# A change to a kernel

A Trainium2 kernel in raw Bass. Each change is traced through the code before it is run; then its result is given, and at the end why.

## The inputs

From the reference program:

~~~python
D_MODEL = 1024
BATCH = 1
SEQ = 256
DEPTH = 1
HEAD_DIM = 64
DIFF_WIDTH = D_MODEL // 2
DIFF_V_DIM = 2 * HEAD_DIM
N_DIFF_HEADS = DIFF_WIDTH // DIFF_V_DIM
MOBA_WIDTH = D_MODEL - DIFF_WIDTH
N_MOBA_HEADS = MOBA_WIDTH // HEAD_DIM
MIX_WIDTH = DIFF_WIDTH + MOBA_WIDTH
DQ_COLS = N_DIFF_HEADS * 2 * HEAD_DIM
DK_COLS = N_DIFF_HEADS * 2 * HEAD_DIM
DV_COLS = N_DIFF_HEADS * DIFF_V_DIM
MQ_COLS = N_MOBA_HEADS * HEAD_DIM
MK_COLS = N_MOBA_HEADS * HEAD_DIM
MV_COLS = N_MOBA_HEADS * HEAD_DIM
IN_WIDTH = DQ_COLS + DK_COLS + DV_COLS + MQ_COLS + MK_COLS + MV_COLS
Q_BLOCK = 128
MOBA_Q_BLOCK = 64
MOBA_BLOCK = 256
MOBA_TOPK = 3
N_BUCKETS = 32
MAX_DISTANCE = 128
N_BIAS_HEADS = N_DIFF_HEADS + N_MOBA_HEADS
N_GROUPS = 4
EXPERTS_PER_GROUP = 8
N_EXPERTS = N_GROUPS * EXPERTS_PER_GROUP
EXPERT_TOPK = 2
EXPERT_FF = D_MODEL // 2
EPS = 1e-6
NEG = -1e30
kernel_name = "hymba_diff_moba_hmoe_block"
_drawn_inputs = setup_inputs
def setup_inputs(seed: int = 0) -> dict:
    key = jax.random.key(seed)
    ks = jax.random.split(key, 24)
    f32 = jnp.float32
    nrm = lambda k, shape, s: jax.random.normal(k, shape, f32) * s
    gain = lambda k, shape: 1.0 + 0.05 * jax.random.normal(k, shape, f32)
    d = D_MODEL
    return {
        "x": nrm(ks[0], (BATCH, SEQ, d), 1.0),
        "c": nrm(ks[1], (BATCH, d), 1.0),
        "w_ada": nrm(ks[2], (DEPTH, d, 6 * d), 0.5 * d ** -0.5),
        "b_ada": nrm(ks[3], (DEPTH, 6 * d), 0.01),
        "pre_mix_gain": gain(ks[4], (DEPTH, d)),
        "post_mix_gain": gain(ks[5], (DEPTH, d)),
        "pre_ffn_gain": gain(ks[6], (DEPTH, d)),
        "post_ffn_gain": gain(ks[7], (DEPTH, d)),
        "w_in": nrm(ks[8], (DEPTH, d, IN_WIDTH), d ** -0.5),
        "lambda_q1": nrm(ks[9], (DEPTH, HEAD_DIM), 0.1),
        "lambda_k1": nrm(ks[10], (DEPTH, HEAD_DIM), 0.1),
        "lambda_q2": nrm(ks[11], (DEPTH, HEAD_DIM), 0.1),
        "lambda_k2": nrm(ks[12], (DEPTH, HEAD_DIM), 0.1),
        "diff_head_gain": gain(ks[13], (DEPTH, DIFF_V_DIM)),
        "w_out": nrm(ks[14], (DEPTH, MIX_WIDTH, d), MIX_WIDTH ** -0.5),
        "rel_bias": nrm(ks[15], (N_BUCKETS, N_BIAS_HEADS), 0.5),
        "w_group": nrm(ks[16], (DEPTH, d, N_GROUPS), d ** -0.5),
        "b_group": nrm(ks[17], (DEPTH, N_GROUPS), 0.01),
        "w_expert": nrm(ks[18], (DEPTH, d, N_EXPERTS), d ** -0.5),
        "b_expert": nrm(ks[19], (DEPTH, N_EXPERTS), 0.01),
        "w_gate": nrm(ks[20], (DEPTH, N_EXPERTS, d, EXPERT_FF), d ** -0.5),
        "w_up": nrm(ks[21], (DEPTH, N_EXPERTS, d, EXPERT_FF), d ** -0.5),
        "w_down": nrm(ks[22], (DEPTH, N_EXPERTS, EXPERT_FF, d), EXPERT_FF ** -0.5),
    }
def setup_inputs(seed=0):
    import zlib
    import numpy as np
    out = dict(_drawn_inputs(seed))
    spreads = {}
    factors = {'post_ffn_gain': 4.15,
     'lambda_q1': 8.0,
     'lambda_k1': 2.767,
     'b_group': 3.262,
     'b_expert': 2.959}
    for name, (base, spread) in spreads.items():
        noise = np.random.default_rng([zlib.crc32(name.encode()), seed]).standard_normal(out[name].shape)
        drawn = base * np.exp(spread * noise) if base else spread * noise
        out[name] = jnp.asarray(drawn.astype(out[name].dtype))
    for name, factor in factors.items():
        out[name] = (out[name] * factor).astype(out[name].dtype)
    return out
~~~

## The kernel

This version passes the check below. Parts that the changes do not touch are left out, as marked.

~~~python
import math
from contextlib import ExitStack
import concourse.bass as bass
from concourse import mybir
P = 128
SEQ, D = 256, 1024
TT = SEQ // P
DC = D // P
HEAD = 64
N_DIFF, N_MOBA = 4, 8
N_BIAS = N_DIFF + N_MOBA
PAIRS = N_DIFF + N_MOBA // 2
N_BUCKETS, MAX_DISTANCE = 32, 128
N_GROUPS, PER_GROUP = 4, 8
N_EXPERTS = N_GROUPS * PER_GROUP
FF = D // 2
FC = FF // P
EPS, NEG = 1e-6, -1e30
# ... lines 19 to 22 left out
UPE = 6
SPLITS = 4
SLOTS = 64
# ... lines 26 to 39 left out
UNIT_AT = {u: n for n, u in enumerate(UNITS)}
ADA_ORDER = [u for u in UNITS if u[0] == "ada"]
# ... lines 42 to 59 left out
def build(nc, x, c, w_ada, b_ada, pre_mix_gain, post_mix_gain, pre_ffn_gain, post_ffn_gain, w_in,
# ... lines 61 to 63 left out
    ALU, ACT, AX = mybir.AluOpType, mybir.ActivationFunctionType, mybir.AxisListType
    ctx = ExitStack()
    with ctx:
        def sb(name, shape, dt=f32, at=ctx):
            return at.enter_context(nc.sbuf_tensor(name, shape, dt))
        def sem(name):
            return ctx.enter_context(nc.semaphore(name))
        W, WL = [], []
        for slot in range(RING):
            with nc.sbuf_tensor(f"W{slot}", [P, UW], f32) as w:
                W.append(w)
            WL.append(sb(f"WL{slot}", [P, UW], f32r))
        X = sb("X", [P, TT, D])
        with nc.sbuf_tensor("Hn", [P, TT, D], f32) as h:
            Hn = h
        HnL = sb("HnL", [P, UW], f32r)
        G2 = sb("G2", [P, D])
        ident = sb("ident", [P, P])
        ones = sb("ones", [P, P])
        ident16 = sb("ident16", [P, P], bf16)
        stack2 = sb("stack2", [P, SLOTS])
        before = sb("before", [P, P])
        slot_no = sb("slot_no", [P, 2 * SLOTS])
        num32 = sb("num32", [P, TT, N_EXPERTS])
        gcols = sb("gcols", [P, DC])
        scol = sb("scol", [P, DC])
        shcol = sb("shcol", [P, DC])
        cS = sb("cS", [P, DC])
        st = sb("st", [P, 64])
        epsb = sb("epsb", [P, 1])
        hgain = sb("hgain", [P, 1])
# ... lines 95 to 114 stand in the diff
        cR, gainR = PT[0:DC, 1, 0:P], PT[0:DC, 1, P:2 * P]
        scaleR, shiftR = PT[0:DC, 1, 2 * P:3 * P], PT[0:DC, 0, 2 * P:3 * P]
# ... lines 117 to 122 stand in the diff
        GU = sb("GU", [P, 2 * FF])
        XT = sb("XT", [P, DC, 2, SLOTS], f32r)
        SG = sb("SG", [P, FC * SLOTS])
        HID = sb("HID", [P, FC, SLOTS])
        HT = sb("HT", [P, FC, 2, SLOTS], f32r)
# ... lines 128 to 134 stand in the diff
        PS = ctx.enter_context(nc.psum_tensor("PS", [P, 8, 512], f32))
        OUT = PS[:, 0:4, :].rearrange("p (t n) f -> p t (n f)", t=TT)
        ACC = PS[:, 4:8, :].rearrange("p (t n) f -> p t (n f)", t=TT)
        line_dram = nc.dram_tensor("line_dram", [N_BIAS, 3 * P], f32).ap()
        unit_in = [sem(f"unit_in{s}") for s in range(RING)]
        spare_in = sem("spare_in")
        ada_used, first_used, win_used = sem("ada_used"), sem("first_used"), sem("win_used")
        first_in = [sem(f"first_in{n}") for n in range(DC)]
        c_mm, gain_mm, gcol_ready, scale_mm, scale_ready, shift_mm, shift_ready, hT_act, hT_dve = (
            sem(n) for n in ("c_mm", "gain_mm", "gcol_ready", "scale_mm", "scale_ready", "shift_mm", "shift_ready", "hT_act", "hT_dve"))
        xT_mm = sem("xT_mm")
        c_in, x_in, ada_b_in, ada_b_rest, pre_gain_in, gain_in, tab_in, lam_in = (
            sem(n) for n in ("c_in", "x_in", "ada_b_in", "ada_b_rest", "pre_gain_in", "gain_in", "tab_in", "lam_in"))
        router_in, hgain_in, line_out, toe_in = (sem(n) for n in ("router_in", "hgain_in", "line_out", "toe_in"))
        mod_zero, rest_zero, consts, table_set, pool_step = (sem(n) for n in ("mod_zero", "rest_zero", "consts", "table_set", "pool_step"))
        c_silu, mod_mm, mod_row = (sem(n) for n in ("c_silu", "mod_mm", "mod_row"))
        stat_sq, stat_std, stat_inv = sem("stat_sq"), sem("stat_std"), sem("stat_inv")
        h_ready, hT_mm, hT_ready = sem("h_ready"), sem("hT_mm"), sem("hT_ready")
        proj_ready, lam_sum, lam_exp, lam_ready = (sem(n) for n in ("proj_ready", "lam_sum", "lam_exp", "lam_ready"))
        score_mm, score_read, negmax, exp_ready, prob_ready = (sem(n) for n in ("score_mm", "score_read", "negmax", "exp_ready", "prob_ready"))
        pt_mm, pt_ready, pv_mm, y_ready = (sem(n) for n in ("pt_mm", "pt_ready", "pv_mm", "y_ready"))
        sq_mm, rms_ready, inv_rms, diag_ready, rms_mm, ydiff_ready = (
# ... lines 157 to 162 stand in the diff
            sem(n) for n in ("onehot_ready", "prep_mm", "gather_mm", "scatT_ready", "xt_ready"))
        gu_read, gt_mm, silu_ready, hid_step, hid_ready = (
            sem(n) for n in ("gu_read", "gt_mm", "silu_ready", "hid_step", "hid_ready"))
        zero_ready, xh_ready, part_ready, rest_ready, h3_ready = (
            sem(n) for n in ("zero_ready", "xh_ready", "part_ready", "rest_ready", "h3_ready"))
        yh_ready, yl_ready, scat_mm = sem("yh_ready"), sem("yl_ready"), sem("scat_mm")
        gu_half, down_half, yh_half, yl_half = sem("gu_half"), sem("down_half"), sem("yh_half"), sem("yl_half")
        cur_ready, pass_shift, final_row, stored = sem("cur_ready"), sem("pass_shift"), sem("final_row"), sem("stored")
        final_scaled = sem("final_scaled")
        gained, warm = sem("gained"), sem("warm")
# ... lines 173 to 194 left out
        def more_passes(eng, most, one_pass, p=1):
# ... lines 196 to 230 left out
        def _(sp):
# ... lines 232 to 260 left out
            def stream(p):
                first = N_EXPERTS * p * UPE
# ... lines 263 to 285 left out
            for part in range(2 * TT):
                t, cols = part // 2, slice(part % 2 * 512, part % 2 * 512 + 512)
# ... lines 288 to 291 left out
        def _(pool):
            def on_all(row, n):
                return bass.AP(row.tensor, row.offset, [[0, P], [1, n]])
# ... lines 295 to 305 left out
            nc.gpsimd.memset(MOD[:, 2 * D:], 0.0).then_inc(rest_zero, 1)
            nc.gpsimd.memset(line[:], NEG).then_inc(pool_step, 1)
            pool.wait_ge(pool_step, 2)
            pool.wait_ge(tab_in, 16)
            spread = buckets()
            for lo, hi, b in spread:
                nc.gpsimd.tensor_scalar(line[:, P - 1 + lo:P + hi], ones[0:N_BIAS, 0:1].to_broadcast([N_BIAS, hi - lo + 1]),
                                        tabT[:, b:b + 1], None, ALU.mult).then_inc(table_set, 1)
            pool.wait_ge(table_set, len(spread))
            pool.dma_start(line_dram, line[:]).then_inc(line_out, 16)
            pool.wait_ge(line_out, 16)
            pool.wait_ge(unit_in[slot_of(UNIT_AT["win", 2, 1])], 16 * uses_of(UNIT_AT["win", 2, 1]))
            pool.dma_start(toe[:], bass.AP(line_dram.tensor, 0, [[1, P], [3 * P, N_BIAS], [1, SEQ]])).then_inc(toe_in, 16)
            pool.wait_ge(unit_in[slot_of(UNIT_AT["win", 3, 1])], 16 * uses_of(UNIT_AT["win", 3, 1]))
            with nc.allow_non_contiguous_dma(reason="router columns"):
                pool.dma_start(gain[:, 1, :], on_all(post_mix_gain, D)).then_inc(gain_in, 16)
                pool.dma_start(gain[:, 2, :], on_all(pre_ffn_gain, D)).then_inc(gain_in, 16)
                pool.dma_start(G2[:], on_all(post_ffn_gain, D)).then_inc(gain_in, 16)
                pool.dma_start(wr[:, :, 0:N_GROUPS], w_group[0].rearrange("(k p) n -> p k n", p=P)).then_inc(router_in, 16)
                pool.dma_start(wr[:, :, N_GROUPS:], w_expert[0].rearrange("(k p) n -> p k n", p=P)).then_inc(router_in, 16)
                pool.dma_start(brow[:, 0:N_GROUPS], b_group).then_inc(router_in, 16)
                pool.dma_start(brow[:, N_GROUPS:], b_expert).then_inc(router_in, 16)
# ... lines 328 to 333 stand in the diff
                                    st[:, 56:56 + n].rearrange("p (n o) -> p n o", o=1).to_broadcast([P, n, P]),
                                    ALU.mult).then_inc(diag_ready, 1)
            pool.wait_ge(gain_in, 48)
            pool.wait_ge(mod_row, 1)
# ... lines 338 to 368 stand in the diff
                        n = experts_before(i, odd, p)
                        pool.wait_ge(prep_mm, n - 1)
                        prepare(i * 2 + odd, odd, i * 2 + (odd + 1 + at), n)
            all_passes(pool, one_pass)
        @block.scalar
        def _(act):
            def broadcast(row, n):
                return bass.AP(row.tensor, row.offset, [[0, P], [1, n]])
# ... lines 377 to 389 left out
            def root_mean(n, source, squares):
                nc.scalar.activation(squares, source, ACT.Square, accum_out=st[:, n:n + 1]).then_inc(stat_sq, 1)
                act.wait_ge(stat_sq, n + 1)
                nc.scalar.activation(st[:, n:n + 1], st[:, n:n + 1], ACT.Sqrt, bias=epsb[:], scale=1.0 / D).then_inc(stat_std, 1)
# ... lines 394 to 402 left out
            for chunk in (0, 2):
# ... lines 404 to 406 left out
                for k in (2 * chunk, 2 * chunk + 1):
                    nc.scalar.activation(hT[:, k, :], PS[:, 4 + chunk, (k % 2) * SEQ:(k % 2 + 1) * SEQ], ACT.Identity,
                                         bias=shcol[:, k:k + 1], scale=scol[:, k:k + 1]).then_inc(hT_act, 1)
# ... lines 410 to 463 left out
            for g in range(N_DIFF, PAIRS):
# ... lines 465 to 469 left out
                if g == 4:
                    act.wait_ge(sq_mm, 1)
                    nc.scalar.activation(st[:, 56:64], PS[:, 7, 0:N_DIFF * TT], ACT.Sqrt, bias=epsb[:],
                                         scale=1.0 / (2 * HEAD)).then_inc(rms_ready, 1)
                part = g - 2
                act.wait_ge(mod_mm, part - 1)
                into = MOD[:, part * D:(part + 1) * D]
                if part == 4:
                    nc.scalar.activation(into, PS[:, 0:2, :].rearrange("p b f -> p (b f)"), ACT.Identity,
                                         bias=ones[:, 0:1]).then_inc(mod_row, 1)
                else:
                    nc.scalar.copy(into, PS[:, 0:2, :].rearrange("p b f -> p (b f)")).then_inc(mod_row, 1)
                outputs(g)
            nc.scalar.activation(st[:, 14:15], epsb[:], ACT.Sqrt).then_inc(warm, 1)
            act.wait_ge(pv_mm, PAIRS)
            act.wait_ge(gained, 3)
            for u in range(SPLITS):
                act.wait_ge(unit_in[ring_slot(0, u)], 16 * uses_of(BASE + u))
                nc.scalar.copy(WH[:, u, :], W[ring_slot(0, u)][:]).then_inc(hi_ready, 1)
            def h2_transposed(t):
                for g in (2 * t, 2 * t + 1):
# ... lines 491 to 513 stand in the diff
                if p:
                    act.wait_ge(scat_mm, N_EXPERTS * p)
                def split_high(i, odd, u):
                    if ahead(i, odd, u, p):
# ... lines 518 to 522 left out
                    source = Hn[:].rearrange("p t f -> p (t f)") if is_spare(i, odd, u, p) else W[ring_slot(odd, u)][:]
                    nc.scalar.copy(WH[:, (UPE * odd + u) % SPLITS, :], source).then_inc(hi_ready, 1)
# ... lines 525 to 552 left out
                def pair(i):
                    for odd in (0, 1):
                        n = experts_before(i, odd, p)
                        turn = turn_in_pass(i, odd)
# ... lines 557 to 590 left out
        def _(dve):
            steps = [0]
            def link(ins):
                steps[0] += 1
                ins.then_inc(dve_step, 1)
                dve.wait_ge(dve_step, steps[0])
# ... lines 597 to 622 left out
            def inverse(n):
                dve.wait_ge(stat_std, n + 1)
                nc.vector.reciprocal(st[:, 48 + n:49 + n], st[:, n:n + 1]).then_inc(stat_inv, 1)
# ... lines 626 to 656 left out
            def scores(g):
# ... lines 658 to 661 left out
                for t, cols, j in ((0, slice(0, P), slice(P - 1, None, -1)), (1, slice(P, 3 * P), slice(2 * P - 1, None, -1))):
                    if g < N_DIFF:
                        bias = toe[:, g:g + 1, j].to_broadcast([P, 2, cols.stop - cols.start])
                    else:
                        h = N_DIFF + 2 * (g - N_DIFF)
                        bias = toe[:, h:h + 2, j]
# ... lines 668 to 707 left out
            nc.vector.reciprocal(st[:, 56:64], st[:, 56:64]).then_inc(inv_rms, 1)
            def scale_diff(half):
                dve.wait_ge(rms_mm, half + 1)
                yd = qkT[:, 2 * half:2 * half + 2, :].rearrange("p h t -> p (h t)")
                nc.vector.scalar_tensor_tensor(yd, yd, hgain[:], PS[:, 7, :], ALU.mult, ALU.mult).then_inc(ydiff_ready, 1)
# ... lines 713 to 716 left out
            probabilities(7)
            scale_diff(1)
            for u in range(SPLITS):
# ... lines 720 to 777 stand in the diff
            link(nc.vector.tensor_scalar(t1, d, 1.0, None, ALU.add))
# ... lines 779 to 802 stand in the diff
                        return
                    n = units_before(i, odd, p, u)
                    dve.wait_ge(hi_ready, n + 1)
                    source, low = W[ring_slot(odd, u)][:], WL[ring_slot(odd, u)][:]
                    if is_spare(i, odd, u, p):
                        source, low = Hn[:].rearrange("p t f -> p (t f)"), HnL[:]
                    nc.vector.tensor_tensor(low, source,
                                            WH[:, (UPE * odd + u) % SPLITS, :].bitcast(f32), ALU.subtract).then_inc(lo_ready, 1)
                def output_low(buf, done):
                    dve.wait_ge(yh_ready, done)
                    nc.vector.scalar_tensor_tensor(YL[:], PS[:, 2:4, :].rearrange("p b f -> p (b f)"), gcol[:, buf:buf + 1],
                                                   YH[:].bitcast(f32), ALU.mult, ALU.subtract).then_inc(yl_ready, 1)
                def last_output(half, done):
                    cols = slice(half * FF, (half + 1) * FF)
# ... lines 817 to 834 left out
                def pair(i):
                    for odd in (0, 1):
                        n = experts_before(i, odd, p)
                        turn = turn_in_pass(i, odd)
# ... lines 839 to 855 left out
            most = most_tokens(dve)
# ... lines 857 to 871 left out
        def _(pe):
# ... lines 873 to 882 left out
            def column(out, rows, gate):
                pe.wait_ge(gate, 16)
                return nc.tensor.matmul(out, rows, ident[0:DC, 0:DC], start=True, stop=True)
            column(PS[:, 0, 0:DC], cR, c_in).then_inc(c_mm, 1)
            column(PS[:, 1, 0:DC], gainR, pre_gain_in).then_inc(gain_mm, 1)
            def transpose_h(t, before_h, bank):
                pe.wait_ge(h_ready, before_h + t + 1)
                for half in range(2):
                    for k in range(4):
                        last = nc.tensor.transpose(PS[:, bank + 2 * t + half, k * P:(k + 1) * P],
                                                   Hn[:, t, (4 * half + k) * P:(4 * half + k + 1) * P], ident[:])
                    last.then_inc(hT_mm, 1)
            def add_rows(out, part, k):
                return nc.tensor.matmul(out, MOD[:, part * D + k * P:part * D + (k + 1) * P], ones[:, 0:1],
                                        start=False, stop=True, skip_group_check=True)
# ... lines 898 to 1051 left out
            def project_out(t, rows, begin, end):
# ... lines 1053 to 1058 left out
                if end:
                    last.then_inc(out_mm, 1)
            pe.wait_ge(ydiff_ready, 2)
            pe.wait_ge(score_read, 2 * PAIRS)
            project_out(1, [0, 1, 2, 3], True, False)
            weigh_values(7)
            pe.wait_ge(mod_row, 4)
# ... lines 1066 to 1089 stand in the diff
            pe.wait_ge(placed, 1)
# ... lines 1091 to 1097 stand in the diff
                        for t in range(TT):
                            for part in range(3):
                                last = nc.tensor.matmul(PS[:, 2, k * SLOTS:(k + 1) * SLOTS], H3[:, part, t, k * P:(k + 1) * P],
                                                        OH[:, buf, t, 0:SLOTS], start=(t == 0 and part == 0),
                                                        stop=(t == TT - 1 and part == 2))
                    last.then_inc(gather_mm, 1)
                def transpose_gate_up(n, blocks=range(2 * FC)):
                    pe.wait_ge(gu_read, n + 1)
                    for q in blocks:
                        last = nc.tensor.matmul(PS[:, 0, q * SLOTS:(q + 1) * SLOTS], GU[:, q * P:(q + 1) * P], stack2[:],
# ... lines 1108 to 1119 stand in the diff
                        pe.wait_ge(ready, n + 1)
                        for t in range(TT):
                            for half in range(2):
                                last = nc.tensor.matmul(PS[:, 4 + 2 * t + half, :], ST[:, buf, t * P:(t + 1) * P],
# ... lines 1124 to 1126 left out
                def unit(n, at, spare, outs):
                    for high in (True, False):
                        pe.wait_ge(hi_ready if high else lo_ready, n + 1)
                        w = WH[:, at % SPLITS, :] if high else (HnL if spare else WL[ring_slot(0, at)])[:]
# ... lines 1131 to 1140 left out
                def last_down(n):
                    pe.wait_ge(hid_ready, n + 1)
                    for half in range(2):
                        for u in (4, 5):
                            for high in (True, False):
                                pe.wait_ge(hi_ready if high else lo_ready, n * UPE + u + 1)
                                w = WH[:, (UPE + u) % SPLITS, :] if high else WL[ring_slot(0, UPE + u)][:]
                                for kk in range(2):
                                    k = 2 * (u - 4) + kk
                                    at = kk * D + half * FF
# ... lines 1151 to 1155 left out
                def last_scatter(n):
                    for half in range(2):
                        for y, ready, part in ((YH, yh_ready, yh_half), (YL, yl_ready, yl_half)):
                            if half == 0:
                                pe.wait_ge(part, p + 1)
                            else:
                                pe.wait_ge(ready, n + 1)
                            for t in range(TT):
                                last = nc.tensor.matmul(PS[:, 4 + 2 * t + half, :], ST[:, 1, t * P:(t + 1) * P],
                                                        y[:, half * FF:(half + 1) * FF],
                                                        start=False, stop=True, skip_group_check=True)
# ... lines 1167 to 1174 stand in the diff
                            k = 4 * (u % 2) + q
                            return (u // 2, XT[:, k, :, :].rearrange("p a s -> p (a s)"),
                                    k == 0 and high, k == DC - 1 and not high)
# ... lines 1178 to 1186 left out
                def pair(i):
                    for odd in (0, 1):
                        n = experts_before(i, odd, p)
                        turn = turn_in_pass(i, odd)
# ... lines 1191 to 1226 left out
~~~

## The check

Each version is built for the chip and then run in the instruction-level simulator with its race detector on. The run must end, and the outputs must be finite and agree with the reference within bounds. A version can fail by a data race, a semaphore race, a deadlock, NaN or inf, wrong values, a read of memory that it has not written, or a refusal by the build. The simulator fills memory that was never written with NaN and refuses most reads of bytes that still belong to an earlier tile.

## Change 1, to the kernel above

~~~diff
--- before.py
+++ after.py
@@ -95,20 +95,27 @@
         wr = sb("wr", [P, DC, N_GROUPS + N_EXPERTS])
         brow = sb("brow", [1, N_GROUPS + N_EXPERTS])
         LE = N_EXPERTS + 1
-        PG = sb("PG", [P, LE, 2, TT])
+        PG = sb("PG", [P, LE, 4, TT])
         posm = PG[:, :, 0, :].rearrange("p e t -> p t e")
-        gates = PG[:, :, 1, :].rearrange("p e t -> p t e")
-        cur = sb("cur", [P, 2, 2, TT])
+        def gates(part):
+            return PG[:, 0:N_EXPERTS, 1 + part, :].rearrange("p e t -> p t e")
+        cur = sb("cur", [P, 2, TT])
+        cur16 = sb("cur16", [P, 2, 3, TT], bf16)
+        gate16 = sb("gate16", [P, TT, N_EXPERTS], bf16)
         maxcnt = sb("maxcnt", [1, 1], i32)
         rt = sb("rt", [P, 10, TT, N_EXPERTS])
         logits = sb("logits", [P, TT, N_GROUPS + N_EXPERTS])
+        row_part = sb("row_part", [P, N_GROUPS + N_EXPERTS])
+        before16 = sb("before16", [P, P], bf16)
+        ones16 = sb("ones16", [P, P], bf16)
+        m16 = sb("m16", [P, TT, N_EXPERTS], bf16)
         early = ExitStack()
         toe = sb("toe", [P, N_BIAS, SEQ], at=early)
         S = sb("S", [P, 2, 2, 3 * P], at=early)
         PT = sb("PT", [P, 2, 3 * P], at=early)
         tabT = sb("tabT", [N_BIAS, N_BUCKETS], at=early)
-        line = sb("line", [N_BIAS, 3 * P], at=early)
         gain = sb("gain", [P, 3, D], at=early)
+        line = gain[0:N_BIAS, 0, 0:3 * P]
         qkT = sb("qkT", [P, 16, SEQ], at=early)
         hT = sb("hT", [P, DC, SEQ], at=early)
         MOD = sb("MOD", [P, 6 * D], at=early)
@@ -117,6 +124,7 @@
         lams = PT[:, 0, 0:4 * HEAD].rearrange("p (n d) -> p n d", n=4)
         early.close()
         sq = MOD[:, 0:D]
+        colR = hT[0:DC, 0, :].rearrange("k (a p) -> k a p", p=P)
         diag = MOD[:, D:2 * D].rearrange("p (n q) -> p n q", n=N_DIFF * TT)
         WH = sb("WH", [P, SPLITS, UW], f32r)
         H3 = sb("H3", [P, 3, TT, D], bf16)
@@ -128,7 +136,6 @@
         YH = sb("YH", [P, D], f32r)
         YL = sb("YL", [P, D], f32r)
         OH = sb("OH", [P, 2, TT, 2 * SLOTS], bf16)
-        OG = sb("OG", [P, 2, TT, 2 * SLOTS])
         ST = sb("ST", [P, 2, SEQ], f32r)
         gcol = sb("gcol", [P, 2])
         junk = W[0][:, 0:D]
@@ -157,6 +164,10 @@
             sem(n) for n in ("sq_mm", "rms_ready", "inv_rms", "diag_ready", "rms_mm", "ydiff_ready"))
         out_mm, x2_ready, logit_mm, dve_step = (sem(n) for n in ("out_mm", "x2_ready", "logit_mm", "dve_step"))
         group_sub, group_exp, pair_sub, pair_exp = (sem(n) for n in ("group_sub", "group_exp", "pair_sub", "pair_exp"))
+        y_sq, y_scaled, stat_sum, col_in, col_mm, red_ready, row_mm, row_ready = (
+            sem(n) for n in ("y_sq", "y_scaled", "stat_sum", "col_in", "col_mm", "red_ready", "row_mm", "row_ready"))
+        cast_ready, h2_ready, first_onehot, gates_ready, pg_filled = (
+            sem(n) for n in ("cast_ready", "h2_ready", "first_onehot", "gates_ready", "pg_filled"))
         routed, pos_mm, placed = (sem(n) for n in ("routed", "pos_mm", "placed"))
         hi_ready, lo_ready, split_used = sem("hi_ready"), sem("lo_ready"), sem("split_used")
         onehot_ready, prep_mm, gather_mm, scatT_ready, xt_ready = (
@@ -328,6 +339,11 @@
             pool.wait_ge(consts, 2)
             nc.gpsimd.tensor_copy(ident16[:], ident[:]).then_inc(consts, 1)
             nc.gpsimd.tensor_tensor(stack2[:], ident[:, 0:SLOTS], ident[:, SLOTS:P], ALU.add).then_inc(consts, 1)
+            nc.gpsimd.tensor_copy(before16[:], before[:]).then_inc(consts, 1)
+            nc.gpsimd.tensor_copy(ones16[:], ones[:]).then_inc(consts, 1)
+            nc.gpsimd.memset(PG[:], -1.0).then_inc(pool_step, 1)
+            pool.wait_ge(pool_step, 3)
+            nc.gpsimd.memset(PG[:, :, 1:4, :], 0.0).then_inc(pg_filled, 1)
             pool.wait_ge(inv_rms, 1)
             n = N_DIFF * TT
             nc.gpsimd.tensor_tensor(diag, ident[:].rearrange("p (o q) -> p o q", o=1).to_broadcast([P, n, P]),
@@ -338,31 +354,42 @@
             nc.gpsimd.tensor_tensor(MOD[:, 2 * D:3 * D], MOD[:, 2 * D:3 * D], gain[:, 1, :], ALU.mult).then_inc(gained, 1)
             pool.wait_ge(mod_row, 3)
             nc.gpsimd.tensor_tensor(MOD[:, 4 * D:5 * D], MOD[:, 4 * D:5 * D], gain[:, 2, :], ALU.mult).then_inc(gained, 1)
+            pool.wait_ge(gained, 2)
+            for part in range(2):
+                pool.dma_start(colR[:, part, :], MOD[0:1, (3 + part) * D:(4 + part) * D].rearrange("o (k p) -> o k p", p=P)).then_inc(col_in, 16)
             pool.wait_ge(mod_row, 4)
             nc.gpsimd.tensor_tensor(G2[:], G2[:], MOD[:, 5 * D:], ALU.mult).then_inc(gained, 1)
             def column(e, buf):
-                nc.gpsimd.tensor_copy(cur[:, buf, :, :], PG[:, bass.ds(e, 1), :, :].rearrange("p e a t -> p (e a) t")).then_inc(cur_ready, 1)
+                nc.gpsimd.tensor_copy(cur[:, buf, :], PG[:, bass.ds(e, 1), 0, :].rearrange("p e t -> p (e t)")).then_inc(cur_ready, 1)
             def prepare(e, buf, m, n):
                 pool.wait_ge(cur_ready, m)
                 if not isinstance(n, int) or n:
-                    pool.wait_ge(onehot_ready, n * (2 * TT))
+                    pool.wait_ge(onehot_ready, n * (TT + 1))
                 column(e + 1, 1 - buf)
                 for t in range(TT):
-                    nc.gpsimd.tensor_scalar(OH[:, buf, t, :], slot_no[:], cur[:, buf, 0, t:t + 1], None,
+                    nc.gpsimd.tensor_scalar(OH[:, buf, t, :], slot_no[:], cur[:, buf, t:t + 1], None,
                                             ALU.is_equal).then_inc(onehot_ready, 1)
-                for t in range(TT):
-                    nc.gpsimd.tensor_scalar(OG[:, buf, t, :], slot_no[:], cur[:, buf, 0, t:t + 1],
-                                            cur[:, buf, 1, t:t + 1], ALU.is_equal, ALU.mult).then_inc(onehot_ready, 1)
+                nc.gpsimd.tensor_copy(cur16[:, buf, :, :], PG[:, bass.ds(e, 1), 1:4, :].rearrange("p e a t -> p (e a) t")).then_inc(onehot_ready, 1)
             def one_pass(p):
                 at = (N_EXPERTS + 1) * p
                 if p == 0:
+                    pool.wait_ge(cast_ready, 1)
+                    nc.gpsimd.tensor_tensor(Hn[:, 0, :], Hn[:, 0, :], H3[:, 0, 0, :], ALU.subtract).then_inc(rest_ready, 1)
+                    pool.wait_ge(cast_ready, 2)
+                    pool.wait_ge(rest_ready, 1)
+                    nc.gpsimd.tensor_tensor(H3[:, 2, 0, :], Hn[:, 0, :], H3[:, 1, 0, :], ALU.subtract).then_inc(h3_ready, 1)
+                    pool.wait_ge(part_ready, 1)
+                    nc.gpsimd.tensor_tensor(Hn[:, 1, :], Hn[:, 1, :], H3[:, 0, 1, :], ALU.subtract).then_inc(rest_ready, 1)
                     pool.wait_ge(placed, 1)
+                    nc.gpsimd.tensor_copy(cur[:, 1, :], PG[:, 1, 0, :]).then_inc(cur_ready, 2)
+                    pool.wait_ge(gates_ready, 1)
+                    nc.gpsimd.tensor_copy(cur16[:, 0, :, :], PG[:, 0, 1:4, :]).then_inc(onehot_ready, TT + 1)
                 else:
                     pool.wait_ge(pass_shift, p)
                     pool.wait_ge(prep_mm, N_EXPERTS * p)
                     pool.wait_ge(cur_ready, at)
-                column(0, 0)
-                prepare(0, 0, at + 1, N_EXPERTS * p)
+                    column(0, 0)
+                    prepare(0, 0, at + 1, N_EXPERTS * p)
                 prepare(1, 1, at + 2, N_EXPERTS * p + 1)
                 with pool.Fori(1, N_EXPERTS // 2) as i:
                     for odd in (0, 1):
@@ -491,23 +518,28 @@
                     act.wait_ge(hT_mm, g + 1)
                     nc.scalar.copy(hT[:, 4 * (g % 2):4 * (g % 2) + 4, t * P:(t + 1) * P],
                                    PS[:, 4 + g, :].rearrange("p (k t) -> p k t", k=4)).then_inc(hT_ready, 1)
+            def root(n):
+                nc.scalar.activation(st[:, n:n + 1], st[:, n:n + 1], ACT.Sqrt, bias=epsb[:], scale=1.0 / D).then_inc(stat_std, 1)
             for t in range(TT):
                 act.wait_ge(out_mm, t + 1)
-                root_mean(2 + 2 * t, OUT[:, t, :], sq)
+                nc.scalar.activation(sq[:, 0:FF], OUT[:, t, 0:FF], ACT.Square, accum_out=st[:, 16 + 2 * t:17 + 2 * t]).then_inc(y_sq, 1)
+                act.wait_ge(y_scaled, t + 1)
+                nc.scalar.activation(sq[:, FF:D], OUT[:, t, FF:D], ACT.Square, accum_out=st[:, 17 + 2 * t:18 + 2 * t]).then_inc(stat_sq, 1)
+                act.wait_ge(stat_sum, t + 1)
+                root(2 + 2 * t)
                 if t:
                     h2_transposed(0)
-                act.wait_ge(x2_ready, t + 1)
+                    h2_transposed(1)
+                act.wait_ge(x2_ready, 2 * t + 2)
                 root_mean(3 + 2 * t, X[:, t, :], sq)
-            h2_transposed(1)
-            for part in range(2):
-                for t in range(TT):
-                    if part:
-                        act.wait_ge(rest_ready, t + 1)
-                    nc.scalar.copy(H3[:, part, t, :], Hn[:, t, :]).then_inc(part_ready, 1)
-            act.wait_ge(group_sub, 1)
+            act.wait_ge(h2_ready, TT)
+            nc.scalar.copy(H3[:, 0, 1, :], Hn[:, 1, :]).then_inc(part_ready, 1)
+            act.wait_ge(group_sub, TT)
             nc.scalar.activation(rt[:, 0, :, 0:N_GROUPS], rt[:, 0, :, 0:N_GROUPS], ACT.Exp).then_inc(group_exp, 1)
-            act.wait_ge(pair_sub, 1)
+            act.wait_ge(pair_sub, TT)
             nc.scalar.activation(st[:, 44:46], st[:, 44:46], ACT.Exp).then_inc(pair_exp, 1)
+            act.wait_ge(rest_ready, TT)
+            nc.scalar.copy(H3[:, 1, 1, :], Hn[:, 1, :]).then_inc(part_ready, 1)
             nc.scalar.activation(st[:, 15:16], epsb[:], ACT.Silu).then_inc(warm, 1)
             act.wait_ge(pos_mm, 1)
             def one_pass(p):
@@ -720,58 +752,109 @@
                 dve.wait_ge(hi_ready, u + 1)
                 nc.vector.tensor_tensor(WL[ring_slot(0, u)][:], W[ring_slot(0, u)][:], WH[:, u, :].bitcast(f32),
                                         ALU.subtract).then_inc(lo_ready, 1)
-            dve.wait_ge(gained, 3)
-            for t in range(TT):
+            dve.wait_ge(col_mm, 1)
+            dve.wait_ge(router_in, 64)
+            both = wr[:].rearrange("p k n -> p (k n)")
+            weighed = rt[:].rearrange("p a t n -> p (a t n)")[:, 0:DC * (N_GROUPS + N_EXPERTS)]
+            link(nc.vector.tensor_copy(shcol[:], PS[:, 7, 0:DC]))
+            link(nc.vector.tensor_copy(scol[:], PS[:, 7, DC:2 * DC]))
+            def on_rows(col):
+                return col.rearrange("p (k o) -> p k o", o=1).to_broadcast([P, DC, N_GROUPS + N_EXPERTS])
+            link(nc.vector.tensor_tensor(weighed.rearrange("p (k n) -> p k n", k=DC), wr[:], on_rows(shcol[:]), ALU.mult))
+            nc.vector.tensor_reduce(row_part[:], weighed.rearrange("p (k n) -> p n k", k=DC), AX.X, ALU.add).then_inc(red_ready, 1)
+            nc.vector.tensor_tensor(wr[:], wr[:], on_rows(scol[:]), ALU.mult).then_inc(red_ready, 1)
+            num4 = num32[:, 0, 0:N_GROUPS]
+            num = num32[:, 0, :]
+            def scale_rows(t):
+                dve.wait_ge(out_mm, t + 1)
+                nc.vector.tensor_tensor(Hn[:, t, FF:D], OUT[:, t, FF:D], MOD[:, 2 * D + FF:3 * D], ALU.mult).then_inc(y_scaled, 1)
+                dve.wait_ge(y_sq, t + 1)
+                link(nc.vector.tensor_tensor(Hn[:, t, 0:FF], OUT[:, t, 0:FF], MOD[:, 2 * D:2 * D + FF], ALU.mult))
+                dve.wait_ge(stat_sq, 3 + 2 * t)
+                nc.vector.tensor_tensor(st[:, 2 + 2 * t:3 + 2 * t], st[:, 16 + 2 * t:17 + 2 * t], st[:, 17 + 2 * t:18 + 2 * t],
+                                        ALU.add).then_inc(stat_sum, 1)
+            def add_rows(t):
                 n = 2 + 2 * t
-                dve.wait_ge(stat_sq, n + 1)
-                link(nc.vector.tensor_tensor(Hn[:, t, :], OUT[:, t, :], MOD[:, 2 * D:3 * D], ALU.mult))
                 inverse(n)
                 dve.wait_ge(stat_inv, n + 1)
-                nc.vector.scalar_tensor_tensor(X[:, t, :], Hn[:, t, :], st[:, 48 + n:49 + n], X[:, t, :],
-                                               ALU.mult, ALU.add).then_inc(x2_ready, 1)
-                dve.wait_ge(x2_ready, t + 1)
+                dve.wait_ge(y_scaled, t + 1)
+                for half in range(2):
+                    cols = slice(half * FF, (half + 1) * FF)
+                    nc.vector.scalar_tensor_tensor(X[:, t, cols], Hn[:, t, cols], st[:, 48 + n:49 + n], X[:, t, cols],
+                                                   ALU.mult, ALU.add).then_inc(x2_ready, 1)
+            def modulate_rows(t):
+                dve.wait_ge(x2_ready, 2 * t + 2)
                 link(nc.vector.tensor_tensor(Hn[:, t, :], X[:, t, :], MOD[:, 4 * D:5 * D], ALU.mult))
-                inverse(n + 1)
-                dve.wait_ge(stat_inv, n + 2)
-                nc.vector.scalar_tensor_tensor(Hn[:, t, :], Hn[:, t, :], st[:, 49 + n:50 + n], MOD[:, 3 * D:4 * D],
-                                               ALU.mult, ALU.add).then_inc(h_ready, 1)
+            def shift_rows(t):
+                n = 3 + 2 * t
+                inverse(n)
+                dve.wait_ge(stat_inv, n + 1)
+                nc.vector.scalar_tensor_tensor(Hn[:, t, :], Hn[:, t, :], st[:, 48 + n:49 + n], MOD[:, 3 * D:4 * D],
+                                               ALU.mult, ALU.add).then_inc(h2_ready, 1)
+            def route(t):
+                def one(k):
+                    return st[:, k + t:k + t + 1]
+                gm, m1, m2, first, d = one(32), one(36), one(38), one(46), one(44)
+                R = [rt[:, k, t, :] for k in range(10)]
+                G, E = logits[:, t, 0:N_GROUPS], logits[:, t, N_GROUPS:]
+                def first_of(vals, most, scratch, numbers):
+                    link(nc.vector.scalar_tensor_tensor(scratch, vals, most, numbers, ALU.is_equal, ALU.mult))
+                    link(nc.vector.tensor_reduce(first, scratch, AX.X, ALU.min))
+                dve.wait_ge(logit_mm, t + 1)
+                link(nc.vector.scalar_tensor_tensor(logits[:, t, :], PS[:, t, 0:N_GROUPS + N_EXPERTS], st[:, 51 + 2 * t:52 + 2 * t], row_part[:],
+                                                    ALU.mult, ALU.add))
+                link(nc.vector.tensor_reduce(gm, G, AX.X, ALU.max))
+                nc.vector.tensor_scalar(R[0][:, 0:N_GROUPS], G, gm, None, ALU.subtract).then_inc(group_sub, 1)
+                first_of(G, gm, R[1][:, 0:N_GROUPS], num4)
+                link(nc.vector.tensor_scalar(R[3][:, 0:N_GROUPS], num4, first, NEG, ALU.not_equal, ALU.mult))
+                link(nc.vector.tensor_tensor(R[4].rearrange("p (g j) -> p g j", g=N_GROUPS), E.rearrange("p (g j) -> p g j", g=N_GROUPS),
+                                             R[3][:, 0:N_GROUPS].rearrange("p (g o) -> p g o", o=1).to_broadcast([P, N_GROUPS, PER_GROUP]),
+                                             ALU.add))
+                link(nc.vector.tensor_reduce(m1, R[4], AX.X, ALU.max))
+                first_of(R[4], m1, R[5], num)
+                link(nc.vector.tensor_scalar(R[6], num, first, None, ALU.is_equal))
+                link(nc.vector.scalar_tensor_tensor(R[7], R[6], 3.0 * NEG, R[4], ALU.mult, ALU.add))
+                link(nc.vector.tensor_reduce(m2, R[7], AX.X, ALU.max))
+                nc.vector.tensor_tensor(d, m2, m1, ALU.subtract).then_inc(pair_sub, 1)
+                first_of(R[7], m2, R[8], num)
+                link(nc.vector.tensor_scalar(R[9], num, first, None, ALU.is_equal))
+                nc.vector.tensor_tensor(m16[:, t, :], R[6], R[9], ALU.add).then_inc(routed, 1)
+            dve.wait_ge(gained, 3)
+            scale_rows(0)
+            add_rows(0)
+            modulate_rows(0)
+            shift_rows(0)
+            scale_rows(1)
+            dve.wait_ge(row_mm, 1)
+            nc.vector.tensor_copy(row_part[:], PS[:, 1, 0:N_GROUPS + N_EXPERTS]).then_inc(row_ready, 1)
+            dve.wait_ge(h2_ready, 1)
+            nc.vector.tensor_copy(H3[:, 0, 0, :], Hn[:, 0, :]).then_inc(cast_ready, 1)
+            add_rows(1)
+            modulate_rows(1)
+            dve.wait_ge(rest_ready, 1)
+            nc.vector.tensor_copy(H3[:, 1, 0, :], Hn[:, 0, :]).then_inc(cast_ready, 1)
+            dve.wait_ge(row_ready, 1)
+            route(0)
+            shift_rows(1)
+            route(1)
             nc.vector.memset(GU[:, 0:256], 0.0).then_inc(zero_ready, 1)
-            for t in range(TT):
-                dve.wait_ge(hT_mm, 2 * (t + 1))
-                dve.wait_ge(part_ready, t + 1)
-                nc.vector.tensor_tensor(Hn[:, t, :], Hn[:, t, :], H3[:, 0, t, :], ALU.subtract).then_inc(rest_ready, 1)
             R = [rt[:, k, :, :] for k in range(10)]
-            L = logits[:]
-            G, E = L[:, :, 0:N_GROUPS], L[:, :, N_GROUPS:]
             g4 = lambda k: rt[:, k, :, 0:N_GROUPS]
+            gw, d, t1 = (st[:, a:a + 2] for a in (34, 44, 40))
             def spread(v, n):
                 return v.rearrange("p (t o) -> p t o", o=1).to_broadcast([P, TT, n])
-            def first_of(vals, most, k, n):
-                a, b = rt[:, k, :, 0:n], rt[:, k + 1, :, 0:n]
-                link(nc.vector.tensor_tensor(a, vals, spread(most, n), ALU.is_equal))
-                link(nc.vector.tensor_tensor(b, a, num32[:, :, 0:n], ALU.mult))
-                link(nc.vector.tensor_reduce(st[:, 46:48], b, AX.X, ALU.min))
-                link(nc.vector.tensor_tensor(a, num32[:, :, 0:n], spread(st[:, 46:48], n), ALU.is_equal))
-                return a
-            dve.wait_ge(logit_mm, 1)
-            link(nc.vector.tensor_copy(L, PS[:, 0, 0:TT * 36].rearrange("p (t n) -> p t n", t=TT)))
-            gm, gw, m1, m2, d, t1 = (st[:, a:a + 2] for a in (32, 34, 36, 38, 44, 40))
-            link(nc.vector.tensor_reduce(gm, G, AX.X, ALU.max))
-            nc.vector.tensor_tensor(g4(0), G, spread(gm, N_GROUPS), ALU.subtract).then_inc(group_sub, 1)
-            gsel = first_of(G, gm, 1, N_GROUPS)
-            link(nc.vector.tensor_scalar(g4(3), gsel, -1.0, -NEG, ALU.add, ALU.mult))
-            link(nc.vector.tensor_tensor(R[4].rearrange("p t (g j) -> p t g j", g=N_GROUPS),
-                                         E.rearrange("p t (g j) -> p t g j", g=N_GROUPS),
-                                         g4(3).rearrange("p t (g o) -> p t g o", o=1).to_broadcast([P, TT, N_GROUPS, PER_GROUP]),
-                                         ALU.add))
-            link(nc.vector.tensor_reduce(m1, R[4], AX.X, ALU.max))
-            o1 = first_of(R[4], m1, 5, N_EXPERTS)
-            link(nc.vector.scalar_tensor_tensor(R[7], o1, 3.0 * NEG, R[4], ALU.mult, ALU.add))
-            link(nc.vector.tensor_reduce(m2, R[7], AX.X, ALU.max))
-            nc.vector.tensor_tensor(d, m2, m1, ALU.subtract).then_inc(pair_sub, 1)
-            o2 = first_of(R[7], m2, 8, N_EXPERTS)
+            dve.wait_ge(pg_filled, 1)
+            dve.wait_ge(pos_mm, 1)
+            dve.wait_ge(routed, TT)
+            place = PS[:, 1, 0:TT * N_EXPERTS].rearrange("p (t n) -> p t n", t=TT)
+            link(nc.vector.scalar_tensor_tensor(R[1], place, 1.0, m16[:], ALU.add, ALU.mult))
+            link(nc.vector.tensor_scalar(posm[:, :, 0:N_EXPERTS], R[1], -1.0, None, ALU.add))
+            for t in range(TT):
+                nc.vector.tensor_scalar(OH[:, 0, t, :], slot_no[:], PG[:, 0, 0, t:t + 1], None, ALU.is_equal).then_inc(first_onehot, 1)
+            nc.vector.tensor_reduce(maxcnt[:], PS[0:1, 1, 64:64 + N_EXPERTS], AX.X, ALU.max).then_inc(placed, 1)
+            dve.wait_ge(part_ready, 2)
+            nc.vector.tensor_tensor(H3[:, 2, 1, :], Hn[:, 1, :], H3[:, 1, 1, :], ALU.subtract).then_inc(h3_ready, 1)
             dve.wait_ge(group_exp, 1)
-            nc.vector.tensor_tensor(R[2], o1, o2, ALU.add).then_inc(routed, 1)
             link(nc.vector.tensor_reduce(gw, g4(0), AX.X, ALU.add))
             link(nc.vector.reciprocal(gw, gw))
             dve.wait_ge(pair_exp, 1)
@@ -779,24 +862,20 @@
             link(nc.vector.reciprocal(t1, t1))
             link(nc.vector.tensor_tensor(t1, t1, gw, ALU.mult))
             link(nc.vector.tensor_tensor(d, d, t1, ALU.mult))
-            link(nc.vector.tensor_tensor(R[6], o1, spread(t1, N_EXPERTS), ALU.mult))
-            link(nc.vector.tensor_tensor(R[9], o2, spread(d, N_EXPERTS), ALU.mult))
-            link(nc.vector.memset(PG[:], -1.0))
-            link(nc.vector.memset(PG[:, :, 1, :], 0.0))
-            link(nc.vector.tensor_tensor(gates[:, :, 0:N_EXPERTS], R[6], R[9], ALU.add))
-            dve.wait_ge(routed, 1)
-            dve.wait_ge(pos_mm, 1)
-            place = PS[:, 1, 0:TT * N_EXPERTS].rearrange("p (t n) -> p t n", t=TT)
-            link(nc.vector.scalar_tensor_tensor(R[1], place, 1.0, R[2], ALU.add, ALU.mult))
-            link(nc.vector.tensor_scalar(posm[:, :, 0:N_EXPERTS], R[1], -1.0, None, ALU.add))
-            nc.vector.tensor_reduce(maxcnt[:], PS[0:1, 1, 64:64 + N_EXPERTS], AX.X, ALU.max).then_inc(placed, 1)
-            for t in range(TT):
-                dve.wait_ge(part_ready, TT + t + 1)
-                nc.vector.tensor_tensor(H3[:, 2, t, :], Hn[:, t, :], H3[:, 1, t, :], ALU.subtract).then_inc(h3_ready, 1)
+            link(nc.vector.tensor_tensor(R[5], R[6], spread(t1, N_EXPERTS), ALU.mult))
+            link(nc.vector.tensor_tensor(R[8], R[9], spread(d, N_EXPERTS), ALU.mult))
+            link(nc.vector.tensor_tensor(R[3], R[5], R[8], ALU.add))
+            for part in range(3):
+                if part < 2:
+                    link(nc.vector.tensor_copy(gate16[:], R[3]))
+                    link(nc.vector.tensor_copy(gates(part), gate16[:]))
+                    link(nc.vector.tensor_tensor(R[3], R[3], gates(part), ALU.subtract))
+                else:
+                    nc.vector.tensor_copy(gates(part), R[3]).then_inc(gates_ready, 1)
             def one_pass(p):
                 if p:
                     dve.wait_ge(scat_mm, N_EXPERTS * p)
-                    dve.wait_ge(onehot_ready, 2 * TT * N_EXPERTS * p)
+                    dve.wait_ge(onehot_ready, (TT + 1) * N_EXPERTS * p)
                     nc.vector.tensor_scalar(PG[:, :, 0, :], PG[:, :, 0, :], -float(SLOTS), None, ALU.add).then_inc(pass_shift, 1)
                 def split_low(i, odd, u):
                     if ahead(i, odd, u, p):
@@ -1066,24 +1145,40 @@
             project_out(0, [0, 1, 2, 3], True, False)
             pe.wait_ge(y_ready, N_DIFF + PAIRS)
             project_out(0, [4, 5, 6, 7], False, True)
+            pe.wait_ge(col_in, 32)
+            for part in range(2):
+                last = nc.tensor.matmul(PS[:, 7, part * DC:(part + 1) * DC], colR[:, part, :], ident[0:DC, 0:DC], start=True, stop=True)
+            last.then_inc(col_mm, 1)
             project_out(1, [4, 5, 6, 7], False, True)
-            pe.wait_ge(router_in, 64)
+            pe.wait_ge(red_ready, 1)
+            pe.wait_ge(x2_ready, 1)
+            nc.tensor.matmul(PS[:, 1, 0:N_GROUPS + N_EXPERTS], ones[:], row_part[:], start=True, stop=False)
+            nc.tensor.matmul(PS[:, 1, 0:N_GROUPS + N_EXPERTS], ones[0:1, :], brow[0:1, :], start=False, stop=True).then_inc(row_mm, 1)
             for t in range(TT):
-                transpose_h(t, 2, 4)
+                for half in range(2):
+                    pe.wait_ge(x2_ready, 2 * t + half + 1)
+                    for k in range(4):
+                        last = nc.tensor.transpose(PS[:, 4 + 2 * t + half, k * P:(k + 1) * P],
+                                                   X[:, t, (4 * half + k) * P:(4 * half + k + 1) * P], ident[:])
+                    last.then_inc(hT_mm, 1)
+            pe.wait_ge(red_ready, 2)
+            for t in range(TT):
                 pe.wait_ge(hT_ready, 2 * (t + 1))
-                lg = PS[:, 0, t * 36:(t + 1) * 36]
+                if t:
+                    pe.wait_ge(row_ready, 1)
                 for k in range(DC):
-                    nc.tensor.matmul(lg, hT[:, k, t * P:(t + 1) * P], wr[:, k, :], start=(k == 0), stop=False)
-                last = nc.tensor.matmul(lg, ones[0:1, :], brow[0:1, :], start=False, stop=True)
-            last.then_inc(logit_mm, 1)
-            pe.wait_ge(routed, 1)
-            m0, m1 = rt[:, 2, 0, :], rt[:, 2, 1, :]
+                    last = nc.tensor.matmul(PS[:, t, 0:N_GROUPS + N_EXPERTS], hT[:, k, t * P:(t + 1) * P], wr[:, k, :],
+                                            start=(k == 0), stop=(k == DC - 1))
+                last.then_inc(logit_mm, 1)
+            pe.wait_ge(consts, 9)
+            pe.wait_ge(routed, TT)
+            m0, m1 = m16[:, 0, :], m16[:, 1, :]
             E = N_EXPERTS
-            nc.tensor.matmul(PS[:, 1, 0:E], before[:], m0, start=True, stop=True)
-            nc.tensor.matmul(PS[:, 1, E:2 * E], ones[:], m0, start=True, stop=False)
-            nc.tensor.matmul(PS[:, 1, E:2 * E], before[:], m1, start=False, stop=True)
-            nc.tensor.matmul(PS[:, 1, 2 * E:3 * E], ones[:], m0, start=True, stop=False)
-            nc.tensor.matmul(PS[:, 1, 2 * E:3 * E], ones[:], m1, start=False, stop=True).then_inc(pos_mm, 1)
+            nc.tensor.matmul(PS[:, 1, 0:E], before16[:], m0, start=True, stop=True)
+            nc.tensor.matmul(PS[:, 1, E:2 * E], ones16[:], m0, start=True, stop=False)
+            nc.tensor.matmul(PS[:, 1, E:2 * E], before16[:], m1, start=False, stop=True)
+            nc.tensor.matmul(PS[:, 1, 2 * E:3 * E], ones16[:], m0, start=True, stop=False)
+            nc.tensor.matmul(PS[:, 1, 2 * E:3 * E], ones16[:], m1, start=False, stop=True).then_inc(pos_mm, 1)
             pe.wait_ge(zero_ready, 1)
             for b in range(4):
                 nc.tensor.matmul(PS[:, 4 + b, :], ident16[:], GU[:, 0:256].bitcast(bf16), start=True, stop=True)
@@ -1091,7 +1186,10 @@
             pe.wait_ge(h3_ready, TT)
             def one_pass(p):
                 def gather(n, buf, turn):
-                    pe.wait_ge(onehot_ready, n * (2 * TT) + TT)
+                    if turn or p:
+                        pe.wait_ge(onehot_ready, n * (TT + 1) + TT)
+                    else:
+                        pe.wait_ge(first_onehot, TT)
                     if turn == 2 or p:
                         pe.wait_ge(yl_ready, n - 1)
                     for k in range(DC):
@@ -1108,12 +1206,13 @@
                                                 start=True, stop=True)
                     last.then_inc(gt_mm, 1)
                 def prepare(n, buf):
-                    pe.wait_ge(onehot_ready, (n + 1) * (2 * TT))
+                    pe.wait_ge(onehot_ready, (n + 1) * (TT + 1))
                     for t in range(TT):
                         nc.tensor.transpose(PS[:, 1, :].bitcast(bf16)[:, t * P:(t + 1) * P], OH[:, buf, t, :], ident16[:])
                     for t in range(TT):
-                        last = nc.tensor.matmul(PS[:, 1, SEQ:SEQ + 1], OG[:, buf, t, :], ones[:, 0:1],
-                                                start=(t == 0), stop=(t == TT - 1))
+                        for part in range(3):
+                            last = nc.tensor.matmul(PS[:, 1, SEQ:SEQ + 1], OH[:, buf, t, :], cur16[:, buf, part, t:t + 1],
+                                                    start=(t == 0 and part == 0), stop=(t == TT - 1 and part == 2))
                     last.then_inc(prep_mm, 1)
                 def scatter(n, buf):
                     for y, ready in ((YH, yh_ready), (YL, yl_ready)):
@@ -1167,8 +1266,9 @@
                     last.then_inc(scat_mm, 1)
                 def gate_up(n, i, odd):
                     pe.wait_ge(xt_ready, n + 1)
-                    pe.wait_ge(scatT_ready, n * 2 + 2)
                     for u in range(4):
+                        if u == 2:
+                            pe.wait_ge(scatT_ready, n * 2 + 2)
                         if u == 3 and is_last(i, odd):
                             transpose_last_gate()
                         def into(q, high):
~~~

### Trace

1. Inventory.
 - Allocation: `PG` gets 4 fields; `cur` shrinks; `cur16`, `gate16`, `row_part`, `before16`, `ones16`, `m16` are new; `line` becomes part of `gain[:, 0]`; `colR` is `hT` row 0; `OG` goes.
 - Semaphores: 13 new.
 - Pool: bf16 constants, `PG` fill, `colR` DMAs, three-part gates, part of the `H3` split.
 - ACT: halved squares, reordered casts.
 - DVE: router weights scaled; routing per `t`; first one-hot.
 - PE: bank 7 columns, bank 1 row, transposes of `X`, logits in banks 0 and 1, bf16 position matmuls, later `scatT_ready` wait.

2. Space and overlay. Persistent growth is 528 (`PG`) - 16 + 24 + 128 + 144 + 256 + 256 + 128 = 1448 bytes; removing `line` frees 3*128*4 = 1536. The early peak therefore does not grow. From the overlay base, early tensors are: toe 0, S 12288, PT 18432, tabT 21504, gain 21632, qkT 33920, hT 50304, MOD 58496. Taking UW = 2048 (`Hn` is viewed as one unit), late ones are: WH 0 to 32768, H3 to 45056, GU to 49152, XT to 53248, YH from 57344, YL to 65536, OH to 66560, ST to 68608.

3. Does the 1536-byte shift let a late write hit a live early read? WH ends at 32768, below qkT at 33920, so ACT's early `WH` copies miss the rows `project_out` reads. WH covers gain, and ACT has `act.wait_ge(gained, 3)`. `H3[:, 0, 0]` reaches qkT, but its DVE copy follows `scale_rows(1)`, which waits `out_mm` 2. OH lies in MOD part 1 (`diag`), consumed before `rms_mm`. Parts 3 and 4 start at 70784, past every late tensor.

4. `line` on `gain[0:12, 0]`: `gain_in` 48 counts gain 1, gain 2 and `G2`, and Pool waits `line_out` 16. Its bytes are where the old `line` stood.

5. `PG`: Pool fills -1, waits `pool_step` 3 (2 were already counted), then zeroes fields 1 to 3 and raises `pg_filled`. DVE waits that before `posm`. `pe.wait_ge(consts, 9)` needs nine increments; four are printed, the others are in left-out lines. Five plain constants (epsb, ident, before, slot_no, num32) would make nine, but this cannot be confirmed.

6. `colR`: Pool waits `gained` 2. ACT's part = g-2 puts shift in part 3 at `mod_row` 2 and scale in part 4 at 3, so both are final. Source is `[1, 8, 128]`, destination `[8, 128]`: equal counts, partition in dim 0 on both sides. The Trainium skill does not say whether the builder wants equal ranks. PE waits `col_in` 32, the full count of both DMAs, so shared increments cannot mislead it. Later ACT writes to `hT` wait `hT_mm`, issued after the column matmuls; the skill's TensorE page says MATMULs complete in program order. The last earlier `hT` readers are not printed.

7. Bank 7: could columns collide with a reader? PE passed `ydiff_ready` 2, after DVE's reads there. DVE copies the columns through `link` before any `x2_ready`; PE rewrites bank 7 only at `x2_ready` 4.

8. Norm for t=0: ACT reads bank 0 while DVE reads bank 1; each changes over only on `y_scaled` or `y_sq`. The skill's PSUM page makes two readers of one bank and quadrant a collision; these two waits prevent it. Counts: half-square gives `stat_sq` 3, DVE waits 3+2*0; `root(2)` gives `stat_std` 3 for `inverse(2)`; `root_mean(3)` gives 4. For t=1 they are 5, then 6. Banks 2 and 3 behave alike.

9. Row and transposes. PE's bank 1 row matmul waits `x2_ready` 1, which follows ACT's bank 1 square through `stat_sum` and `stat_std`. DVE reads it after `row_mm`; PE's t=1 logits wait `row_ready`. Transposes wait `x2_ready` 1, 2, 3, 4, matching the two half increments per tile. `red_ready` 2 covers the scaled `wr`.

10. Deadlock at t=1? ACT: `y_sq` 2, `stat_sum` 2, `root(4)`, then `hT_mm` 1 to 4. PE's last transpose needs `x2_ready` 4, from `add_rows(1)`, which needs only `root(4)`. DVE's earlier `rest_ready` and `row_mm` waits need Pool after `cast_ready` 1 and PE after `x2_ready` 1. `route(0)` needs `hT_ready` 2; `shift_rows(1)` needs `stat_std` 6. No cycle appears.

11. Routing values. X times scaled weights, times inverse RMS, plus shift times weights plus bias, equals the old logits apart from rounding. `st[:, 51 + 2 * t]` is `inverse(3 + 2t)`: 51 and 53, both waited. Equality times number, then min, gives the first index as before. The mask gives 0 or NEG. Masks and 0/1 matrices are exact in bf16 with fp32 sums. `routed` 2 follows DVE's linked bank 1 read.

12. `H3`: Pool and DVE alternate through `cast_ready` 1, `rest_ready` 1, `cast_ready` 2; ACT's `part_ready` 1 allows Pool's third subtraction, `rest_ready` 2 allows the second cast, and `part_ready` 2 allows DVE's last part. `h3_ready` is one from each engine; PE waits 2, so needs both. SP's reuse of `Hn` is not printed.

13. First expert. DVE writes `OH[:, 0]` and raises `first_onehot` to 2, which gather(0) waits for. Pool adds 3 to `onehot_ready` with `cur16[:, 0]` after `gates_ready`; PE's prepare(0) waits 3. `cur_ready` becomes 2, which prepare(1) needs; prepares 1 to 31 reach 33 = `at` of pass 1, then 34 for its first. `onehot_ready` is 96 per pass, as DVE waits. In the middle, n=10 waits `prep_mm` 9: expert 8, the previous user of that buffer, is done with `OH` and `cur16`.

14. Does Pool's read of `PG[:, 1, 0, :]` race with DVE's gate writes? These go to fields 1 and 2, then 3; field 0 is disjoint bytes. `PG[:, 0, 1:4, :]` is read after `gates_ready`.

15. Gate column: bf16 `OH` against three bf16 parts, six matmuls, one start and one stop, fp32 output; the parts sum back to nearly full fp32.

16. `gate_up`: units 0 and 1 write bank 0, units 2 and 3 bank 1, because the return gives `u // 2`. Bank 1 alone holds the transposes and gate column, so waiting at `u == 2` protects it.

17. Weighing. No fault is established. Left open are the nine `consts` increments, the rank of the `colR` DMA, the last earlier `hT` readers and SP's wait before refilling `Hn`. The riskiest new access is the bank 1 reuse across `OUT`, row, logits and positions, closed by `x2_ready`, `row_ready` and `routed`. The forecast is a pass.

Verdict before the run: it passes the check (chance of passing: 77 in 100).

### Result

The version passed the check.

## Why change 1 passed

A near version failed with a data race:

~~~text
RaceCondition: Single-core race (core 0)
WRITE(WH) without proper synchronization with prior op READ(qkT) which is PE instruction #335, but this WRITE is only synchronized with PE instructions through #333.
Prior Instruction I-3890 :  PE Matmult out=[dt.float32@PS_set+512:[[4096, 128], [1, 512]]] in=[dt.float32@W0_set+512:[[2048, 128], [1, 512]], dt.float32@qkT_set:[[4096, 128], [1, 128]]] start_tensor_calc=True stop_tensor_calc=False tile_size=(128, 128) tile_position=(0, 0) 
Current Instruction I-1191 : ACT TensorCopy wait:S[unit_in7]>=64 out=[dt.float32r@WH_set+6144:[[8192, 128], [1, 2048]]] in=[dt.float32@W7_set:[[2048, 128], [1, 2048]]]  update:S[hi_ready]++1
~~~

From that version to this one:

~~~diff
--- before.py
+++ after.py
@@ -115,6 +115,6 @@
         PT = sb("PT", [P, 2, 3 * P], at=early)
         tabT = sb("tabT", [N_BIAS, N_BUCKETS], at=early)
-        line = sb("line", [N_BIAS, 3 * P], at=early)
-        gain = sb("gain", [P, 2, D], at=early)
+        gain = sb("gain", [P, 3, D], at=early)
+        line = gain[0:N_BIAS, 0, 0:3 * P]
         qkT = sb("qkT", [P, 16, SEQ], at=early)
         hT = sb("hT", [P, DC, SEQ], at=early)
@@ -330,6 +330,6 @@
             pool.wait_ge(unit_in[slot_of(UNIT_AT["win", 3, 1])], 16 * uses_of(UNIT_AT["win", 3, 1]))
             with nc.allow_non_contiguous_dma(reason="router columns"):
-                pool.dma_start(gain[:, 0, :], on_all(post_mix_gain, D)).then_inc(gain_in, 16)
-                pool.dma_start(gain[:, 1, :], on_all(pre_ffn_gain, D)).then_inc(gain_in, 16)
+                pool.dma_start(gain[:, 1, :], on_all(post_mix_gain, D)).then_inc(gain_in, 16)
+                pool.dma_start(gain[:, 2, :], on_all(pre_ffn_gain, D)).then_inc(gain_in, 16)
                 pool.dma_start(G2[:], on_all(post_ffn_gain, D)).then_inc(gain_in, 16)
                 pool.dma_start(wr[:, :, 0:N_GROUPS], w_group[0].rearrange("(k p) n -> p k n", p=P)).then_inc(router_in, 16)
@@ -352,7 +352,7 @@
             pool.wait_ge(gain_in, 48)
             pool.wait_ge(mod_row, 1)
-            nc.gpsimd.tensor_tensor(MOD[:, 2 * D:3 * D], MOD[:, 2 * D:3 * D], gain[:, 0, :], ALU.mult).then_inc(gained, 1)
+            nc.gpsimd.tensor_tensor(MOD[:, 2 * D:3 * D], MOD[:, 2 * D:3 * D], gain[:, 1, :], ALU.mult).then_inc(gained, 1)
             pool.wait_ge(mod_row, 3)
-            nc.gpsimd.tensor_tensor(MOD[:, 4 * D:5 * D], MOD[:, 4 * D:5 * D], gain[:, 1, :], ALU.mult).then_inc(gained, 1)
+            nc.gpsimd.tensor_tensor(MOD[:, 4 * D:5 * D], MOD[:, 4 * D:5 * D], gain[:, 2, :], ALU.mult).then_inc(gained, 1)
             pool.wait_ge(gained, 2)
             for part in range(2):
~~~

The fragile place is the overlay of late `WH` on early `qkT`. ACT writes `WH[:, u, :]` while PE is still in `project_out`, which reads `qkT`. ACT waits `pv_mm`, `gained` 3 and `unit_in`; `gained` 3 needs `mod_row` 4, and PE issues `project_out(0, [0, 1, 2, 3], True, False)` only after that same value. Nothing orders the copy after that read, so only placement protects it.

From the overlay base, `WH` ends at 4 × 8192 = 32768. `toe`, `S`, `PT` and `tabT` end at 21632. With `gain = sb("gain", [P, 3, D], at=early)`, 12288 bytes, `qkT` starts at 33920, which is 1152 bytes clear. The starting kernel, with a separate `line`, had it at 35456.

The near version kept `line` (1536) and cut `gain` to two rows (8192). `qkT` then starts at 31360, so 1408 bytes lie under `WH` slot 3, bytes 24576 to 32768. The message names exactly this: a write at `WH_set+6144`, slot 3, against the read of `qkT_set` by PE #335, with ACT synchronized only through #333. Rule, from the Trainium skill's architecture page and the message: engines are ordered only by semaphores, so accesses of two engines to shared bytes, at least one of them a write, need a wait.

On a chip. No chip run of this version is shown, and a pass in the simulator leaves that open.

The trace in hindsight. Step 3 decided it: "WH ends at 32768, below qkT at 33920" is the line that keeps the near version's race out, and step 2's offsets recount correctly. Step 17 nevertheless named bank 1 as the riskiest access.

One false detail: step 10 says "DVE's earlier `rest_ready`", but `dve.wait_ge(rest_ready, 1)` stands after `add_rows(1)` and `modulate_rows(1)`; of the two waits named, only `row_mm` comes earlier. No cycle follows either way.

Step 5 guessed at five `consts` increments, step 6 left the `colR` rank open, and step 12 left SP's refill of `Hn` open. The pass settles all three for the build and simulator. Steps 6 and 16 also leaned on left-out lines.

To carry over. When an early overlay tensor is removed, shrunk or folded into another, recompute in bytes where each later early tensor starts, and check it against every late tensor written before the last early read, unless a semaphore orders the two.
